# A change to a kernel

A Trainium2 kernel in raw Bass. Each change is traced through the code before it is run; then its result is given, and at the end why.

## The inputs

From the reference program:

~~~python
D_MODEL = 1024
BATCH = 1
SEQ = 256
DEPTH = 2
GRID_W = 64
CTX_LEN = 256
Q_BLOCK = 128
ROPE_BASE = 10000.0
EPS = 1e-6
MLA_HEADS = 8
MLA_NOPE = 64
MLA_ROPE = 32
MLA_QK = MLA_NOPE + MLA_ROPE
MLA_V = 64
MLA_Q_RANK = 384
MLA_KV_RANK = 256
GQA_HEADS = 8
GQA_KV_HEADS = 2
GQA_GROUP = GQA_HEADS // GQA_KV_HEADS
GQA_DIM = 64
FOUR_GROUPS = 4
FOUR_GROUP_DIM = 128
FOUR_WIDTH = FOUR_GROUPS * FOUR_GROUP_DIM
D_FF = 2816
CONV_W = 3
N_BRANCH = 3
KV_COLS = MLA_KV_RANK + MLA_ROPE + 2 * GQA_KV_HEADS * GQA_DIM
Q_COLS = MLA_Q_RANK + GQA_HEADS * GQA_DIM
FOUR_START = KV_COLS + Q_COLS
GATE_START = FOUR_START + FOUR_WIDTH
IN_COLS = GATE_START + N_BRANCH * D_MODEL
A_HEADS = 8
A_HEAD_DIM = 64
A_WIDTH = A_HEADS * A_HEAD_DIM
DILATED_PATTERNS = ((128, 1), (512, 4), (2048, 16))
A_HALF_STEPS = 64
A_BLOCK = 64
REL_BUCKETS = 32
REL_MAX_DISTANCE = 1024
B_HEADS = 4
B_KEY_DIM = 128
B_VAL_DIM = 256
B_K_WIDTH = B_HEADS * B_KEY_DIM
B_V_WIDTH = B_HEADS * B_VAL_DIM
CHUNK = 32
def setup_inputs(seed=0):
    out = dict(first_inputs(seed))
    for name, value in second_inputs(seed + 1).items():
        if name != "x":
            out[name + "_2"] = value
    return out
def setup_inputs(seed=0):
    import zlib
    import numpy as np
    out = dict(_drawn_inputs(seed))
    spreads = {}
    factors = {'ctx': 2.968,
     'b_mod': 3.808,
     'g_norm1': 8.0,
     'g_norm2': 6.056,
     'g_cq': 8.0,
     'g_ckv': 8.0,
     'g_qn_mla': 8.0,
     'g_kn_mla': 8.0,
     'g_qn_gqa': 8.0,
     'g_kn_gqa': 8.0,
     'conv_b': 8.0,
     'gla_gate_up_2': 2.674,
     'gla_gate_bias_2': 7.741,
     'gla_norm_2': 28.764,
     'hgrn_lower_bounds_2': 8.0,
     'hgrn_norm_2': 25.542,
     'rel_bias_2': 8.0}
    for name, (base, spread) in spreads.items():
        noise = np.random.default_rng([zlib.crc32(name.encode()), seed]).standard_normal(out[name].shape)
        drawn = base * np.exp(spread * noise) if base else spread * noise
        out[name] = __import__('jax').numpy.asarray(drawn.astype(out[name].dtype))
    for name, factor in factors.items():
        out[name] = (out[name] * factor).astype(out[name].dtype)
    return out
~~~

## The kernel

This version passes the check below. Parts that the changes do not touch are left out, as marked.

~~~python
from contextlib import ExitStack
import concourse.bass as bass
import numpy as np
from concourse import mybir
F32 = mybir.dt.float32
F32R = mybir.dt.float32r
U32 = mybir.dt.uint32
ALU = mybir.AluOpType
ACT = mybir.ActivationFunctionType
AX = mybir.AxisListType
P = 128
D = 1024
KD = D // P
SEQ = 256
# ... lines 15 to 26 left out
KF = D_FF // P
MOD = 6 * D
MOD_TILES = MOD // P
# ... lines 30 to 36 left out
KM = MIX // P
AT_QA, AT_KA, AT_VA, AT_QB, AT_KB, AT_VB = 0, 512, 1024, 1536, 2048, 2560
AT_LR, AT_GATE_AB = 3584, 3616
C_HEADS, C_DIM = 12, 128
C_WIDTH = C_HEADS * C_DIM
GROUP = 2
C_GROUPS = C_HEADS // GROUP
CHUNK = 32
CHUNKS = SEQ // CHUNK
# ... lines 46 to 53 left out
COLS = 256
CHUNK8 = KD * COLS
DOWN_ROWS = (6, 6, 5, 5)
AFTER_DOWN = tuple(COLS * k for k in DOWN_ROWS[1:] + (KD,))
OUT_ROWS = 6
# ... lines 59 to 71 left out
class Units:
    def __init__(self):
        self.turn, self.made, self.reads = 0, 0, [0] * GEMM_BANKS
        self.loop = None
    def bank(self):
        b = self.turn % GEMM_BANKS
        self.turn += 1
        self.reads[b] += 1
        return b
    def event(self):
        self.made += 1
        return self.made_now()
    def made_now(self):
        return self.made if self.loop is None else self.loop[0] * self.loop[1] + self.made
# ... lines 86 to 93 left out
    def leave(self, times):
        _, events, per, made, reads = self.loop
        assert self.made - made == events and [a - b for a, b in zip(self.reads, reads)] == per
        self.made = made + times * events
        self.reads = [r + times * p for r, p in zip(reads, per)]
        self.loop = None
class Tally:
# ... lines 101 to 110 left out
    def leave(self, times):
        _, per, n = self.loop
# ... lines 113 to 117 left out
    def next(self, loads=1):
# ... lines 119 to 138 left out
def two_block_kernel(nc, a, out):
    ctx = ExitStack()
    with ctx:
        def sb(name, shape, dt=F32):
            return ctx.enter_context(nc.sbuf_tensor(name, shape, dt))
        def sem(name):
            return ctx.enter_context(nc.semaphore(name))
        pb = [ctx.enter_context(nc.psum_tensor(f"bank{i}", [P, 512], F32)) for i in range(8)]
# ... lines 147 to 156 left out
        eps = sb("eps", [P, 4])
# ... lines 158 to 160 left out
        RAW, SPLIT, ACTS, X = (sum(SIZES[:i]) for i in range(4))
# ... lines 162 to 173 left out
        def view(at, *shape):
            return shaped(rows(P, at, int(np.prod(shape))), shape)
# ... lines 176 to 223 left out
        xT = parts("x_turned", ACTS, KD, SEQ)
        sgT = view(ACTS + 4096, KM, SEQ)
        resets = view(ACTS + 7168, 512)
        ones = view(ACTS + 7680, P)
        tri = nc.alloc_sbuf_tensor_at("tri", [P, 2, P], U32, offset=arena_at + 4 * (ACTS + 7840))
# ... lines 229 to 235 stand in the diff
        qbT, kbT = view(X + 17920, 4, SEQ), view(X + 18944, 4, SEQ)
        vb = view(X + 19968, 2, D)
        gate_ab = view(X + 22016, 2, 4, SEQ)
        lrT = rows(2 * GATE_RANK, X + 24064, SEQ)
        up_sb = shaped(rows(2 * GATE_RANK, X + 16384, 2 * 512), (2, 512))
# ... lines 241 to 248 left out
        c_in = [view(X + 17920 + i * 3072, 6, 512) for i in range(2)]
        C_Q, C_K, C_G, C_V = 0, 1, 3, 5
# ... lines 251 to 256 left out
        gemm_done = sem("gemm_done")
# ... lines 258 to 275 left out
        d_ready, exps_ready = sem("d_ready"), sem("exps_ready")
        qe_ready, kd_ready, qd_ready = sem("qe_ready"), sem("kd_ready"), sem("qd_ready")
# ... lines 278 to 289 left out
        def _(pe):
            u = Units()
            ring = Ring(landed)
            fine = Tally(fine_ready)
# ... lines 294 to 302 left out
            def split_weights(k, n, loads=1):
                ring.next(loads)
                p = fine.n % PAIRS
                pe.wait_ge(fine_ready, fine.next())
# ... lines 307 to 313 left out
            def end(mm):
                mm.then_inc(gemm_done, 1)
                u.event()
            def evacuated(reads=None):
                for b in range(GEMM_BANKS):
                    if u.reads[b]:
                        pe.wait_ge(bank_read[b], u.reads_now(b) if reads is None else reads[b])
# ... lines 321 to 465 left out
            def heads_loop(heads, score, value, p_sb, pT_sb, keys_of, scores_read, fill, fills, after):
                base = seen[scores_read].n
                seen[scores_read].next(heads)
                for i in range(heads + 3):
                    if i < heads:
# ... lines 471 to 474 left out
                        nc.tensor.matmul(pb[4 + J % 2][:, 0:keys_of(i)[1] * P], q, k, start=True, stop=True).then_inc(scores_done, 1)
# ... lines 476 to 581 left out
            def ffn_down(l):
                nt = items_of(l)
                made = seen[m_done].n
                with pe.Fori(0, D // COLS) as i:
                    enter_loop(i, nt, 3 + nt, [1] * 4, True)
                    k0, accs = 0, []
                    for part, rows in enumerate(DOWN_ROWS):
                        w = split_weights(rows, COLS)
                        pe.wait_ge(m_done, made + k0 + rows)
# ... lines 591 to 636 left out
            def features():
                w = split_weights(KD, COLS)
                for j in range(2):
                    feature_product(w, KD, j * P, xT, SEQ)
            def tokens():
                w = split_weights(KD, COLS)
                for t in range(2):
                    token_product(xT, t, w, COLS)
            def scan_scores(d):
                e_run, e_q, e_last, e_k, span2, span3 = decay[d]
                older, newer = (0, 1) if d == 0 else (1, 0)
                tiles = [(h, t) for t in range(2) for h in range(GROUP)]
                seen_next(qe_ready)
                ps = begin()
                for j, (h, t) in enumerate(tiles):
                    c = h * SEQ + t * P
                    nc.tensor.matmul(ps[:, j * P:(j + 1) * P], e_k[:, c:c + P], e_q[:, c:c + P], start=True, stop=True,
                                     skip_group_check=True)
                seen_next(kd_ready)
                seen_next(qd_ready)
                for j, (h, t) in enumerate(tiles):
                    c = h * SEQ + t * P
                    for pair in range(2):
                        sk, tq = [CHUNK * (2 * pair + side) for side in (older, newer)]
                        nc.tensor.matmul(ps[sk:sk + CHUNK, j * P + tq:j * P + tq + CHUNK], e_last[:, c + sk:c + sk + CHUNK],
                                         e_run[:, c + tq:c + tq + CHUNK], start=True, stop=True, skip_group_check=True)
                seen_next(span2_ready)
                for j, (h, t) in enumerate(tiles):
                    c = h * SEQ + t * P
                    sk, tq = 64 * older, 64 * newer
                    mm = nc.tensor.matmul(ps[sk:sk + 64, j * P + tq:j * P + tq + 64], span2[:, c + sk:c + sk + 64],
                                          span2[:, c + tq:c + tq + 64], start=True, stop=True, skip_group_check=True)
                end(mm)
                seen_next(span3_ready)
                ps = begin()
                for h in range(GROUP):
                    sk, tq = [h * SEQ + P * side for side in (older, newer)]
                    mm = nc.tensor.matmul(ps[:, h * P:(h + 1) * P], span3[:, sk:sk + P], span3[:, tq:tq + P], start=True, stop=True)
                end(mm)
                return list(u.reads)
# ... lines 677 to 725 left out
            for _ in range(2):
                features()
            evacuated()
            filled = [0]
            def fill():
                features() if filled[0] < 4 else tokens()
                filled[0] += 1
            def turned_out(i):
                if i % HEADS == HEADS - 1:
                    evacuated()
# ... lines 736 to 741 left out
            for _ in range(2):
                features()
            for grp in range(2):
                for d in range(2):
                    scored = scan_scores(d)
                    if grp == 0:
                        features()
                if grp:
                    scan_norm(B_VAL)
                scan_out(B_VAL, vb[:, :, grp * 512:(grp + 1) * 512], pb[6:8], scored)
            scan_norm(B_VAL)
            mixer_out(2 + 2)
            turn_x(X_UPDATES + 1, X_UPDATES + 2)
# ... lines 755 to 775 stand in the diff
            u = Units()
            ring = Ring(landed)
            coarse = Tally(coarse_ready)
            done = Tally(act_done)
            seen = {s: Tally(s) for s in (x_done, h_ready, raw_ready, ssh_ready, max_done, pT_done, mid_ready, lng_ready,
# ... lines 781 to 787 left out
            def take():
                b = u.bank()
                act.wait_ge(gemm_done, u.event())
                return b, pb[b]
            def skip(n=1):
                for _ in range(n):
                    u.bank()
                    u.event()
            def read(ins, b):
                ins.then_inc(bank_read[b], 1)
            def step(ins):
                ins.then_inc(act_done, 1)
                done.next()
            def settle():
                act.wait_ge(act_done, done.now())
            def evacuated():
                for b in range(GEMM_BANKS):
                    if u.reads[b]:
                        act.wait_ge(bank_read[b], u.reads_now(b))
            def seen_next(s, by=1):
                act.wait_ge(s, seen[s].next(by))
# ... lines 809 to 818 stand in the diff
            def coarse_of(dst):
                b, ps = take()
                n = dst.shape[1] * dst.shape[2]
                nc.scalar.copy(dst, ps[:, 0:n].rearrange("p (k t) -> p k t", k=dst.shape[1])).then_inc(act_coarse, 1)
            mod_chunks = [0]
            def mod_chunk(last=False):
                if mod_chunks[0]:
                    skip()
                if not last:
                    ring.next()
                    skip()
                    mod_chunks[0] += 1
            def sqrt_table():
                step(nc.scalar.activation(small[:, 94:95], eps[:, 0:1], ACT.Sqrt))
            def squares_of_x(nt, updates=None):
                for t in range(nt):
                    if updates:
                        act.wait_ge(x_done, updates - nt + t + 1)
                    step(nc.scalar.activation(squares[:, t * D:(t + 1) * D], x_tok[:, t, :], ACT.Square, accum_out=small[:, t:t + 1]))
            def norm(l, second, nt, updates):
# ... lines 839 to 841 left out
                settle()
                nc.scalar.activation(small[:, 4:4 + nt], small[:, 0:nt], ACT.Sqrt, scale=1.0 / D,
                                     bias=eps[:, 0:1]).then_inc(roots_ready, 1)
                if l == second == 0:
                    split(CHUNK8)
                act.wait_ge(mod_ready, 1 if l == second == 0 else 2)
                before = seen[h_ready].n
                for t in range(nt):
# ... lines 850 to 852 left out
                    for k in range(4):
                        m = nc.scalar.activation(affine[:, t % 2, k, :], ps[:, k * P:(k + 1) * P], ACT.Identity,
                                                 scale=mod_gain[:, l, second, k, t // 2:t // 2 + 1],
                                                 bias=mod_t[:, l, 3 * KD * second + k, t // 2:t // 2 + 1])
# ... lines 857 to 883 left out
            def latents(l):
# ... lines 885 to 895 left out
                nc.scalar.activation(small[:, 24:28], small[:, 16:20], ACT.Sqrt, scale=1.0 / KV_RANK,
                                     bias=eps[:, 0:1]).then_inc(roots_ready, 1)
                nc.scalar.activation(small[:, 28:28 + full], small[:, 20:20 + full], ACT.Sqrt, scale=1.0 / Q_RANK,
                                     bias=eps[:, 0:1]).then_inc(roots_ready, 1)
                for t in range(4):
                    b, ps = take()
                    for k in range(2):
                        mm = nc.scalar.activation(latkv[:, k, t * P:(t + 1) * P], ps[:, k * P:(k + 1) * P], ACT.Identity,
                                                  scale=cols[:, 2 * l, T_CKV + k:T_CKV + k + 1])
# ... lines 905 to 907 left out
            def heads_prep(l):
# ... lines 909 to 912 left out
                def roots_of(which, kind):
                    heads, d = (GQA_HEADS_OF[kind], GQA_DIM) if which else (HEADS, MLA_QK)
                    scale, e = (1.0 / d, 0) if kind == "k" else (1.0, 1 + which)
                    seen_next(ssh_ready)
                    nc.scalar.activation(small[:, 16 + 8 * which:16 + 8 * which + heads], small[:, 8 * which:8 * which + heads],
                                         ACT.Sqrt, scale=scale, bias=eps[:, e:e + 1]).then_inc(rsh_ready, 1)
                def turned_mla(kind, t):
                    for h0 in range(0, HEADS, 4):
                        dst = kT[:, h0:h0 + 4, t * P:(t + 1) * P] if kind == "k" else qT[t][:, 0, h0:h0 + 4, :]
# ... lines 922 to 968 left out
            def heads_loop(heads, p_sb, pT_sb, keys_of, s_in, fill, fills, after):
                made = []
                for i in range(heads + 2):
# ... lines 972 to 980 left out
                    if i >= 2:
# ... lines 982 to 984 left out
                        if i >= 4:
                            act.wait_ge(gemm_done, made[i - 4])
                        nc.scalar.copy(pT_sb[:, J % 2, 0:nk], pb[6 + J % 2][:, 0:nk]).then_inc(pT_copied, 1)
# ... lines 988 to 1026 left out
            def ffn_up(l):
                ns = items_of(l) // 2
                n = items_of(l) * P
                def middle(acc, j, c):
                    b, ps = take()
                    nc.scalar.activation(acc[:, j, 0:n], ps[:, 0:n], ACT.Identity,
                                         scale=cols[:, 2 * l, bass.ds(c + T_TAP1, 1)],
                                         bias=cols[:, 2 * l + 1, bass.ds(c + T_CONVB, 1)]).then_inc(conv_mid, 1)
                    return b, u.reads_now(b)
                def pair(f, used):
# ... lines 1037 to 1040 left out
                    for j, (b, v) in enumerate(taps):
                        act.wait_ge(bank_read[b], v)
                        nc.scalar.activation(conv_a[:, j, 0:n], conv_a[:, j, 0:n], ACT.Silu).then_inc(silu_done, 1)
# ... lines 1044 to 1071 left out
            copy_out(cols[:, C_SHEET, 0:2 * KD], n=2 * KD)
            evacuated()
            nc.scalar.activation(sil_c[:, :, :], cols[:, C_SHEET, 0:2 * KD].rearrange("p (s k) -> p k s", s=2),
                                 ACT.Silu).then_inc(silu_ready, 1)
            act.wait_ge(x_loaded, 32)
            squares_of_x(4)
            skip(FIRST_MOD)
            [ring.next() for _ in range(FIRST_MOD)]
            for s in range(C_SHEET):
                copy_out(cols[:, s, 0:SHEET_ROWS[s]], n=SHEET_ROWS[s])
            skip(FIRST_MOD // 2 + 1)
            updates = 0
            for l in range(DEPTH):
# ... lines 1085 to 1090 left out
                if l == 0:
                    mod_chunk(last=True)
                    skip()
                split(SLOT, 3)
# ... lines 1095 to 1098 left out
                norm(l, 1, items_of(l), updates)
                ffn_up(l)
                ffn_down(l)
                updates += 4 * items_of(l)
                seen[y_ready].next(KD)
            def turn_x():
# ... lines 1105 to 1119 stand in the diff
                read(nc.scalar.copy(sT[:, 1, d * GROUP:(d + 1) * GROUP, :],
                                    ps[:, 0:GROUP * P].rearrange("p (h t) -> p h t", h=GROUP)), b)
            exps = [0]
            def exponentials(d, unit):
                run, mid, last, inv = decay[d][0:4]
                seen_next(d_ready, 3)
                n = 5 * exps[0]
# ... lines 1127 to 1133 stand in the diff
                nc.scalar.activation(run, run, ACT.Exp, scale=unit).then_inc(exps_ready, 1)
            def scan_norm(banks, scale):
                seen_next(scan_read)
                act.wait_ge(y_ready, seen[y_ready].n)
                for j, ps in enumerate(banks):
                    step(nc.scalar.activation(osb[:, j * 512:(j + 1) * 512], ps[:, :], ACT.Copy, scale=scale))
                for j, ps in enumerate(banks):
                    m = nc.scalar.activation(osq[:, j * 512:(j + 1) * 512], ps[:, :], ACT.Square, scale=scale)
# ... lines 1142 to 1150 stand in the diff
                    if c > 0:
                        split(OUT_ROWS * COLS)
                    u.event()
                    if c < D // COLS - 1:
                        split(OUT_ROWS * COLS)
                    elif following:
                        split(following)
                    skip(2)
            def layer_norm():
                for t in range(2):
                    seen_next(ln_root)
                    nc.scalar.activation(small[:, 80 + t:81 + t], small[:, 73 + 2 * t:74 + 2 * t], ACT.Sqrt,
                                         bias=eps[:, 3:4]).then_inc(roots_ready, 1)
            turn_x()
            split(CHUNK8)
            copy_out(lrT, 2 * GATE_RANK, SEQ)
            for dst in (qaT, kaT):
                for c in range(2):
                    features(ACT.Copy, lambda j: dst[:, 2 * c + j, :])
            for c in range(2):
                tokens(va[:, :, c * COLS:(c + 1) * COLS])
            skip(2 * B_HEADS)
            for d in range(2):
                features(ACT.Silu, lambda j: sgT[:, 2 * d + j, :])
                if d:
                    seen_next(lng_ready)
                evacuated()
                step(nc.scalar.activation(zt.rearrange("p (h t) -> p h t", h=B_HEADS), gate_ab[:, d, :, :], ACT.Abs))
                settle()
                step(nc.scalar.activation(zt, zt, ACT.Exp, scale=-1.0))
                settle()
                nc.scalar.activation(zt, zt, ACT.Ln, bias=1.0).then_inc(abs_ready, 1)
            filled = [0]
            def fill():
                c = filled[0]
                filled[0] += 1
                if c < 2:
                    features(ACT.Copy, lambda j: qbT[:, 2 * c + j, :], scale=B_KEY ** -0.5)
                elif c < 4:
                    features(ACT.Copy, lambda j: kbT[:, 2 * (c - 2) + j, :])
                else:
                    tokens(vb[:, :, (c - 4) * COLS:(c - 3) * COLS])
            def turned_out(i):
                if i % HEADS == HEADS - 1:
                    skip()
            heads_loop(2 * HEADS, pr2, prT2, lambda i: SEQ, s_sb, fill, AB_FILLS, turned_out)
            for c in range(2, 4):
                features(ACT.Silu, lambda j: sgT[:, 2 * c + j, :])
            exponentials(0, 1.0 / 16.0)
            seen[y_ready].next(2)
            for grp in range(2):
                for d in range(2):
                    scan_scores(d)
                    if (grp, d) != (1, 1):
                        exponentials(1 - d, 1.0 / 16.0)
                    if grp == 0:
                        features(ACT.Silu, lambda j: sgT[:, 2 * (4 + d) + j, :], following=OUT_ROWS * COLS if d else CHUNK8)
                if grp == 1:
                    split(OUT_ROWS * COLS)
                    scan_root(B_VAL)
                scan_norm(pb[6:8], 1.0)
            scan_root(B_VAL)
            mixer_out(CHUNK8)
            layer_norm()
            act.wait_ge(lb_diff, 1)
            nc.scalar.activation(lbv[:, 1, :], lbv[:, 0, :], ACT.Sigmoid).then_inc(lb_ready, 1)
            turn_x()
            def input_half(g, which):
                return lambda j: c_in[g % 2][:, which, j * SEQ:(j + 1) * SEQ]
            def log_gates(g):
# ... lines 1221 to 1258 stand in the diff
        def _(dve):
            u = Units()
            done = Tally(dve_done)
            coarse = Tally(coarse_ready)
            slots = [0]
# ... lines 1264 to 1266 left out
            def take():
                b = u.bank()
                dve.wait_ge(gemm_done, u.event())
                return b, pb[b]
            def skip(n=1):
                for _ in range(n):
                    u.bank()
                    u.event()
            def read(ins, b):
                ins.then_inc(bank_read[b], 1)
            def step(ins):
                ins.then_inc(dve_done, 1)
                done.next()
            def settle():
                dve.wait_ge(dve_done, done.now())
            def link(ins):
                step(ins)
                settle()
            def evacuated():
                for b in range(GEMM_BANKS):
                    if u.reads[b]:
                        dve.wait_ge(bank_read[b], u.reads_now(b))
            def seen_next(s, by=1):
                dve.wait_ge(s, seen[s].next(by))
            def copy_out(dst, m=P, n=512):
                b, ps = take()
                read(nc.vector.tensor_copy(dst, ps[0:m, 0:n]), b)
            def fine(size):
                s, p = slots[0] % RING, coarse.n % PAIRS
                slots[0] += 1
                dve.wait_ge(coarse_ready, coarse.next())
                nc.vector.tensor_tensor(w_fi[:, p, 0:size], raw_w[:, s, 0:size], w_co[:, p, 0:size].bitcast(F32),
                                        ALU.subtract).then_inc(fine_ready, 1)
# ... lines 1300 to 1311 left out
            def made(unit):
                dve.wait_ge(gemm_done, unit[1])
                return unit[0], pb[unit[0]]
            def mod_out(unit, l, c, n):
                b, ps = made(unit)
                at = slice(2 * c, 2 * (c + n))
                bias = cols[:, 5, l * MOD_TILES + 2 * c:l * MOD_TILES + 2 * (c + n)]
                bias = bias.rearrange("p (m s) -> p m s", s=1).to_broadcast([P, 2 * n, 2])
# ... lines 1320 to 1341 left out
            def norm(l, second, nt):
# ... lines 1343 to 1345 left out
                for t in range(nt):
                    if t >= 2:
                        dve.wait_ge(gemm_done, used[t - 2])
# ... lines 1349 to 1390 left out
            def latents(l):
# ... lines 1392 to 1408 left out
                for t in range(4):
                    if t >= 2:
                        dve.wait_ge(gemm_done, used[t - 2])
# ... lines 1412 to 1425 left out
            def heads_prep(l):
# ... lines 1427 to 1433 left out
                def finish(which, kind, t):
# ... lines 1435 to 1452 left out
                    if t < 2:
                        link(m)
                        half = rope.shape[3]
                        part = out[:, :, d - 2 * half:d].rearrange("p h (f e) -> p h f e", f=2)
# ... lines 1457 to 1476 left out
                chunk = None
                for s, (kind, t) in enumerate(tiles):
# ... lines 1479 to 1493 left out
                    if chunks:
                        mod_chunk(chunks[0])
                        chunk = chunks[1]
# ... lines 1497 to 1542 left out
            def merge(l):
                n = items_of(l) * P
                with dve.Fori(0, KD // 2) as i:
# ... lines 1546 to 1548 left out
                    for f in range(2):
# ... lines 1550 to 1558 left out
                        for br in range(3):
                            b, ps = take()
                            dve.wait_ge(bank_read[sigmoids[br][0]], sigmoids[br][1])
                            dst = tmp[:, br - 1, 0:n] if br else y
# ... lines 1563 to 1571 left out
            def add_to_x(use, t, c, s, b, ps, k):
                gates, pieces = gate_b[use], piece[use]
# ... lines 1574 to 1643 left out
            for b in range(GEMM_BANKS):
                nc.vector.memset(pb[b][:, 0:COLS], 0.0).then_inc(banks_cleared, 1)
# ... lines 1646 to 1664 left out
            for l in range(DEPTH):
# ... lines 1666 to 1679 left out
                fine(SLOT)
# ... lines 1681 to 1690 left out
            step(nc.vector.memset(ones, 1.0))
            link(nc.vector.memset(resets, 1.0))
            step(nc.vector.memset(resets.rearrange("p (c t) -> p c t", t=CHUNK)[:, :, 0:1], 0.0))
# ... lines 1694 to 1697 left out
            def chunk(following=CHUNK8, units=2):
                fine(following)
                skip(units)
            scans = [0]
            def decays(d, g):
                run, mid, last = decay[d][0:3]
                scans[0] += 1
                if d == 0:
                    link(nc.vector.tensor_tensor_scan(run, resets, g, 0.0, ALU.mult, ALU.add))
                else:
                    link(nc.vector.tensor_tensor_scan(run[:, ::-1], resets, g[:, ::-1], 0.0, ALU.mult, ALU.add))
                rv, mv, lv = [v.rearrange("p (c t) -> p c t", t=CHUNK) for v in (run, mid, last)]
                ref, end = (CHUNK // 2 - 1, CHUNK - 1) if d == 0 else (CHUNK // 2, 0)
                shape = [P, GROUP * CHUNKS, CHUNK]
# ... lines 1712 to 1719 stand in the diff
                step(nc.vector.tensor_copy(near[:, :, 0:8:4], total[:, :, 1:6:4]))
                step(nc.vector.tensor_copy(near[:, :, 3:8:4], total[:, :, 2:7:4]))
                settle()
                nc.vector.tensor_tensor(far[:, :, 0:8:7], far[:, :, 1:7:5], total[:, :, 1:7:5], ALU.add).then_inc(d_ready, 1)
            def factors(d, scan, q, k):
                run, mid, last, inv, span2, _ = decay[d]
                dve.wait_ge(exps_ready, 5 * scan + 4)
                step(nc.vector.tensor_tensor(mid, mid, q, ALU.mult))
                nc.vector.tensor_tensor(inv, inv, k, ALU.mult).then_inc(qe_ready, 1)
                near = spans[d][:, 0, :].rearrange("p (a c) -> p a c", c=4)
                for src, half in ((last, d), (run, 1 - d)):
                    seen_next(kd_ready if src is last else qd_ready)
                    o, i = [v.rearrange("p (a c t) -> p a c t", c=4, t=CHUNK)[:, :, 2 * half:2 * half + 2, :] for v in (span2, src)]
                    by = near[:, :, 2 * half:2 * half + 2].rearrange("p a (c o) -> p a c o", o=1).to_broadcast([P, 2 * GROUP, 2, CHUNK])
                    m = nc.vector.tensor_tensor(o, i, by, ALU.mult)
                    if src is last:
                        step(m)
                m.then_inc(span2_ready, 1)
            masked = []
            def scan_scores(d):
                b, ps = take()
                if masked:
                    dve.wait_ge(bank_read[masked[-1][0]], masked[-1][1])
                masked.append((b, u.reads_now(b)))
                mask = tri[:, d, :].rearrange("p (o t) -> p o t", o=1).to_broadcast([P, 2 * GROUP, P])
                read(nc.vector.copy_predicated(sT[:, 0, :, :], mask, ps[:, :].rearrange("p (k t) -> p k t", k=2 * GROUP)), b)
                made(later())
            def roots():
                b = u.bank()
                u.event()
                return b, u.reads_now(b)
            def scan_norm(V, f0, gain0, gates, root):
                nv = V // P
                units = GROUP * nv
                dve.wait_ge(bank_read[root[0]], root[1])
# ... lines 1755 to 1786 left out
            def layer_norm(l):
                settle()
                dve.wait_ge(ln_loaded, 32 * (l + 1))
                for t in range(2):
                    nc.vector.bn_aggr(small[:, 72 + 2 * t:74 + 2 * t], small[:, 16 + 12 * t:28 + 12 * t]).then_inc(ln_root, 1)
                    seen_next(roots_ready)
                    link(nc.vector.reciprocal(small[:, 82 + t:83 + t], small[:, 80 + t:81 + t]))
                    xs = x_tok[:, t, :]
                    link(nc.vector.tensor_scalar(xs, xs, small[:, 72 + 2 * t:73 + 2 * t], small[:, 82 + t:83 + t],
                                                 ALU.subtract, ALU.mult))
                    link(nc.vector.tensor_tensor(xs, xs, lnb[:, 0, :], ALU.mult))
                    nc.vector.tensor_tensor(xs, xs, lnb[:, 1, :], ALU.add).then_inc(x_done, 1)
            turn_x()
            chunk(units=1)
            for _ in range(6):
                chunk()
            for d in range(2):
                for h in range(B_HEADS):
                    b, ps = take()
                    at = T_GATE_BIAS + d * B_HEADS + h
                    read(nc.vector.tensor_scalar(gate_ab[:, d, h, :], ps[:, 0:SEQ], cols[:, 4, at:at + 1], None, ALU.add), b)
            for d in range(2):
                chunk()
# ... lines 1810 to 1814 left out
            def turned_out(i):
                if i % HEADS < HEADS - 1:
                    return
                at = slice(i // HEADS * P, (i // HEADS + 1) * P)
                b, ps = take()
                read(nc.vector.tensor_tensor(ya, ps[:, :].rearrange("p (k t) -> p k t", k=4), sgT[:, 0:4, at], ALU.mult), b)
                dve.wait_ge(bank_read[b], u.reads_now(b))
# ... lines 1822 to 1828 stand in the diff
            for _ in range(2):
                chunk()
            def flat(v):
                return v.rearrange("p h t -> p (h t)")
            def heads_of(v, scan):
                grp = scan // 2
                return flat(v[:, 2 * grp:2 * grp + 2, :])
            def ab_norm(grp, root):
                scan_norm(B_VAL, 4 + 4 * grp, T_GLA + 4 * grp, sgT[:, 4 + 4 * grp:8 + 4 * grp, :], root)
# ... lines 1838 to 1841 left out
            for scan in range(4):
# ... lines 1843 to 1845 left out
                scan_scores(d)
                if scan == 3:
                    fine(OUT_ROWS * COLS)
                    ab_norm(0, roots())
# ... lines 1850 to 1853 left out
                if grp == 0:
                    chunk(OUT_ROWS * COLS if d else CHUNK8)
            root = roots()
            ab_norm(1, root)
            mixer_out(CHUNK8)
# ... lines 1859 to 1862 left out
            link(nc.vector.tensor_scalar(lbv[:, 2, :], lbv[:, 1, :], -1.0, 1.0, ALU.mult, ALU.add))
            turn_x()
            def forget(g):
                c = c_in[g % 2]
                evacuated()
                for d in range(2):
                    for h in range(GROUP):
                        hd, at = GROUP * g + h, slice(h * SEQ, (h + 1) * SEQ)
                        step(nc.vector.tensor_scalar(c[:, C_G + d, at], c[:, C_K + d, at], lbv[:, 2, hd:hd + 1],
                                                     lbv[:, 1, hd:hd + 1], ALU.mult, ALU.add))
                    settle()
                    nc.vector.tensor_scalar(c[:, C_K + d, :], c[:, C_G + d, :], -1.0, 1.0, ALU.mult, ALU.add).then_inc(f_ready, 1)
            def c_decays(g, d):
                dve.wait_ge(gate_ready, 2 * g + d + 1)
                decays(d, c_in[g % 2][:, C_G + d, :])
            def c_factors(g, d):
                factors(d, 4 + 2 * g + d, c_in[g % 2][:, C_Q, :], c_in[g % 2][:, C_K + d, :])
            def c_norm(g, root):
                scan_norm(C_DIM, 2 * g, T_HGRN + 2 * g, sgT[:, 2 * (g % 2):2 * (g % 2) + 2, :], root)
# ... lines 1882 to 1918 stand in the diff
        def _(pool):
            loads = [0]
            def load(dst, src):
                pool.dma_start(dst, src).then_inc(loaded, 16)
                loads[0] += 1
            def rows(sheet, at, ap, n):
                load(sheets[at:at + n, sheet, :], ap.rearrange("(k p) -> k p", p=P))
# ... lines 1926 to 1939 left out
            load(onehot_sb, a["c_onehot"])
            load(rel_sb, a["rel_bias_2"])
            load(lncount_sb, a["c_lncount"])
            load(dft_d[:, :, :], a["c_dft_d"].rearrange("p (s n) -> p s n", s=2))
            load(rope_m[:, :, :, :], a["c_rope_m"].rearrange("(t p) (s n) -> p t s n", p=P, s=2))
            load(rope_g[:, :, :, :], a["c_rope_g"].rearrange("(t p) (s n) -> p t s n", p=P, s=2))
            for l in range(DEPTH):
                for at, name, n in ((0, "g_qn_mla", 96), (96, "g_kn_mla", 96), (192, "g_qn_gqa", 64), (256, "g_kn_gqa", 64)):
                    load(g_rows[:, l, at:at + n], row_bcast(a[name], l * n, n))
            assert loads[0] == OTHER_LOADS, loads
            updates = 0
            heads = 0
            for l in range(DEPTH):
# ... lines 1953 to 1958 left out
                pool.wait_ge(gemm_done, projected[l])
# ... lines 1960 to 1968 left out
                def gates(use):
# ... lines 1970 to 1976 left out
                made = KF * l
# ... lines 1978 to 1981 left out
                def fine(f):
                    nc.gpsimd.tensor_tensor(mid(mT_parts[1], f), mid(mT, f), mid(mT_parts[0], f).bitcast(F32),
                                            ALU.subtract).then_inc(m_done, 1)
                pool.wait_ge(mid_ready, made + 2)
                coarse(0)
                with pool.Fori(0, KF - 1) as i:
                    pool.wait_ge(mid_coarse, i + (made + 1))
                    pool.wait_ge(mid_ready, i + (made + 3))
                    coarse(i + 1)
                    fine(i)
                pool.wait_ge(mid_coarse, made + KF)
# ... lines 1993 to 2009 left out
            def scan(d, q, k):
                run, _, last, _, _, span3 = decay[d]
                pool.wait_ge(exps_ready, 5 * n_scans[0] + 2)
                nc.gpsimd.tensor_tensor(last, last, k, ALU.mult).then_inc(kd_ready, 1)
                pool.wait_ge(exps_ready, 5 * n_scans[0] + 5)
                nc.gpsimd.tensor_tensor(run, run, q, ALU.mult).then_inc(qd_ready, 1)
                n_scans[0] += 1
                far = spans[d][:, 1, :].rearrange("p (h c) -> p h c", h=GROUP)
# ... lines 2018 to 2037 left out
        def _(sp):
            n = [0]
            kinds = {"mm": gemm_done, "fine": fine_ready}
            def load(pieces):
                if n[0] >= RING:
                    kind, v = slot_release[n[0] - RING]
                    sp.wait_ge(kinds[kind], v)
                fill(n[0] % RING, pieces)
                n[0] += 1
# ... lines 2047 to 2068 left out
            for l in range(DEPTH):
# ... lines 2070 to 2084 left out
                load([w_o[:, 0:3, 0:COLS], w_o[:, 3:6, 0:COLS], w_o[:, 6:8, 0:COLS]])
# ... lines 2086 to 2088 left out
                for j in range(2):
                    at = times * 2 * COLS + j * D_FF
                    load([w_up[:, :, at:at + COLS]])
                rows = np.cumsum((0,) + DOWN_ROWS).tolist()
                stream(D // COLS, 4, lambda i, j: [w_down[:, rows[j]:rows[j + 1], bass.ds(i * COLS, COLS)]])
            def out_weights(w):
                for c in range(0, D, COLS):
                    for part in range(2):
                        load([w[:, OUT_ROWS * part:OUT_ROWS * (part + 1), c:c + COLS]])
            w_ab = kview(a["w_in_ab_2"][0])
            load([w_ab[:, :, AT_LR:AT_LR + P]])
            chunks(w_ab, AT_QA, AT_QB)
            chunks(w_ab, AT_GATE_AB, AT_GATE_AB + A_WIDTH)
            chunks(w_ab, AT_QB, AT_LR)
# ... lines 2103 to 2112 stand in the diff
    f = np.float32
    tok = np.arange(SEQ)
    ang = 2 * np.pi * np.outer(tok, tok) / SEQ
    norm = 1.0 / np.sqrt(SEQ * P)
    dft_l = np.concatenate([np.cos(ang), np.sin(ang)], 1) * norm
    lane = np.arange(P)
# ... lines 2119 to 2163 left out
~~~

## The check

Each version is built for the chip and then run in the instruction-level simulator with its race detector on. The run must end, and the outputs must be finite and agree with the reference within bounds. A version can fail by a data race, a semaphore race, a deadlock, NaN or inf, wrong values, a read of memory that it has not written, or a refusal by the build. The simulator fills memory that was never written with NaN and refuses most reads of bytes that still belong to an earlier tile.

## Change 1, to the kernel above

~~~diff
--- before.py
+++ after.py
@@ -229,7 +229,8 @@
         y2T = parts("mixed", X, KM, SEQ)
         decay = [[view(X + 6144 + (6 * d + j) * 512, 512) for j in range(6)] for d in range(2)]
         sT = view(X + 12288, 2, 2 * GROUP, P)
-        spans = [view(X + 13312 + d * 2 * GROUP * CHUNKS, 2, GROUP * CHUNKS) for d in range(2)]
+        totals, spans = [[view(X + 13312 + (2 * e + d) * 2 * GROUP * CHUNKS, 2, GROUP * CHUNKS) for d in range(2)]
+                         for e in range(2)]
         osb = view(X + 15360, D)
         osq = view(X + 16384, D)
         rsd = view(X + 17408, 512)
@@ -755,21 +756,24 @@
             for _ in range(3):
                 features()
             tokens()
-            features()
+            for _ in range(3):
+                features()
             for g in range(C_GROUPS):
                 v = c_in[g % 2][:, C_V, :].rearrange("p (t n) -> p t n", t=2)
-                more = g + 1 < C_GROUPS
+                more, gates = g + 1 < C_GROUPS, g + 2 < C_GROUPS
                 for d in range(2):
                     scored = scan_scores(d)
-                    if more:
-                        features()
+                if more:
+                    features()
                 scan_out(C_DIM, v, [pb[6 + g % 2]], scored)
                 if more:
-                    features()
+                    tokens()
                 scan_norm(C_DIM)
                 if more:
-                    tokens()
                     features()
+                if gates:
+                    for _ in range(2):
+                        features()
             mixer_out(C_GROUPS)
         @block.scalar
         def _(act):
@@ -809,10 +813,10 @@
             def copy_out(dst, m=P, n=512):
                 b, ps = take()
                 read(nc.scalar.copy(dst, ps[0:m, 0:n]), b)
-            def split(size, loads=1):
+            def split(size, loads=1, ahead=0):
                 s, v = ring.next(loads)
                 act.wait_ge(landed[s], v)
-                act.wait_ge(gemm_done, u.made_now())
+                act.wait_ge(gemm_done, u.made_now() + ahead)
                 p = coarse.n % PAIRS
                 nc.scalar.copy(w_co[:, p, 0:size], raw_w[:, s, 0:size]).then_inc(coarse_ready, 1)
                 coarse.next()
@@ -1105,15 +1109,19 @@
                 for t in range(2):
                     for half in range(2):
                         coarse_of(xT[0][:, 4 * half:4 * half + 4, t * P:(t + 1) * P])
-            def features(func, dst, scale=1.0, following=CHUNK8):
-                split(following)
+            def features_out(func, dst, scale=1.0):
                 for j in range(2):
                     b, ps = take()
                     read(nc.scalar.activation(dst(j), ps[:, 0:SEQ], func, scale=scale), b)
+            def features(func, dst, scale=1.0, following=CHUNK8):
+                split(following)
+                features_out(func, dst, scale)
+            def tokens_out(dst):
+                for t in range(2):
+                    copy_out(dst[:, t, :], n=COLS)
             def tokens(dst):
                 split(CHUNK8)
-                for t in range(2):
-                    copy_out(dst[:, t, :], n=COLS)
+                tokens_out(dst)
             def scan_scores(d):
                 skip()
                 b, ps = take()
@@ -1127,7 +1135,7 @@
                 exps[0] += 1
                 nc.scalar.activation(inv, mid, ACT.Exp, scale=-unit).then_inc(exps_ready, 1)
                 nc.scalar.activation(last, last, ACT.Exp, scale=unit).then_inc(exps_ready, 1)
-                nc.scalar.activation(spans[d], spans[d], ACT.Exp, scale=unit).then_inc(exps_ready, 1)
+                nc.scalar.activation(spans[d], totals[d], ACT.Exp, scale=unit).then_inc(exps_ready, 1)
                 act.wait_ge(exps_ready, n + 1)
                 nc.scalar.activation(mid, mid, ACT.Exp, scale=unit).then_inc(exps_ready, 1)
                 act.wait_ge(exps_ready, n + 3)
@@ -1142,9 +1150,10 @@
                     if j < len(banks) - 1:
                         step(m)
                 m.then_inc(o_sq, 1)
-            def scan_root(V):
-                b, ps = take()
-                read(nc.scalar.activation(rsd, ps[:, :], ACT.Sqrt, scale=1.0 / V, bias=eps[:, 3:4]), b)
+            def scan_root(V, unit=None):
+                b, made = unit or (u.bank(), u.event())
+                act.wait_ge(gemm_done, made)
+                read(nc.scalar.activation(rsd, pb[b][:, :], ACT.Sqrt, scale=1.0 / V, bias=eps[:, 3:4]), b)
                 seen[y_ready].next()
             def mixer_out(following):
                 for c in range(D // COLS):
@@ -1221,38 +1230,46 @@
                 for d in range(2):
                     seen_next(f_ready)
                     nc.scalar.activation(c_in[g % 2][:, C_G + d, :], c_in[g % 2][:, C_G + d, :], ACT.Ln).then_inc(gate_ready, 1)
-            def out_gate(g, following=CHUNK8):
-                features(ACT.Silu, lambda j: sgT[:, 2 * (g % 2) + j, :], following=following)
+            def out_gate(g):
+                return lambda j: sgT[:, 2 * (g % 2) + j, :]
             def values(g):
-                tokens(c_in[g % 2][:, C_V, :].rearrange("p (t n) -> p t n", t=2))
+                return c_in[g % 2][:, C_V, :].rearrange("p (t n) -> p t n", t=2)
             for d in range(2):
                 features(ACT.Sigmoid, input_half(0, C_K + d))
             features(ACT.Silu, input_half(0, C_Q))
             log_gates(0)
-            values(0)
-            out_gate(0)
+            tokens(values(0))
             exponentials(0, 1.0)
             exponentials(1, 1.0)
+            features(ACT.Silu, out_gate(0))
+            for d in range(2):
+                features(ACT.Sigmoid, input_half(1, C_K + d))
+            log_gates(1)
             for g in range(C_GROUPS):
-                more = g + 1 < C_GROUPS
-                scan_scores(0)
+                more, gates = g + 1 < C_GROUPS, g + 2 < C_GROUPS
+                for d in range(2):
+                    scan_scores(d)
                 if more:
-                    features(ACT.Sigmoid, input_half(g + 1, C_K))
-                scan_scores(1)
-                if more:
-                    features(ACT.Sigmoid, input_half(g + 1, C_K + 1))
+                    split(CHUNK8)
+                    exponentials(0, 1.0)
+                    exponentials(1, 1.0)
+                    split(CHUNK8, ahead=2)
+                    features_out(ACT.Silu, input_half(g + 1, C_Q))
                 else:
                     split(OUT_ROWS * COLS)
                 scan_norm([pb[6 + g % 2]], C_DIM ** -0.5)
                 if more:
-                    features(ACT.Silu, input_half(g + 1, C_Q))
-                scan_root(C_DIM)
-                if more:
-                    values(g + 1)
-                    log_gates(g + 1)
-                    exponentials(0, 1.0)
-                    out_gate(g + 1, CHUNK8 if g + 2 < C_GROUPS else OUT_ROWS * COLS)
-                    exponentials(1, 1.0)
+                    tokens_out(values(g + 1))
+                    split(CHUNK8 if gates else OUT_ROWS * COLS)
+                    root = u.bank(), u.event()
+                    features_out(ACT.Silu, out_gate(g + 1))
+                    scan_root(C_DIM, root)
+                else:
+                    scan_root(C_DIM)
+                if gates:
+                    for d in range(2):
+                        features(ACT.Sigmoid, input_half(g + 2, C_K + d))
+                    log_gates(g + 2)
             mixer_out(None)
             layer_norm()
         @block.vector
@@ -1712,8 +1729,7 @@
                 nc.vector.tensor_tensor(lv, rv[:, :, end:end + 1].to_broadcast(shape), rv, ALU.subtract).then_inc(d_ready, 1)
                 nc.vector.tensor_tensor(mv, rv, rv[:, :, ref:ref + 1].to_broadcast(shape), ALU.subtract).then_inc(d_ready, 1)
                 total = rv[:, :, end].rearrange("p (h c) -> p h c", h=GROUP)
-                near, far = [spans[d][:, k, :].rearrange("p (h c) -> p h c", h=GROUP) for k in range(2)]
-                step(nc.vector.memset(spans[d], 0.0))
+                near, far = [totals[d][:, k, :].rearrange("p (h c) -> p h c", h=GROUP) for k in range(2)]
                 settle()
                 step(nc.vector.tensor_tensor(far[:, :, 1:7:5], total[:, :, 2:6:3], total[:, :, 3:5], ALU.add))
                 step(nc.vector.tensor_copy(far[:, :, 2:6:3], total[:, :, 3:5]))
@@ -1822,7 +1838,10 @@
                 split_here([v[:, 0:4, at] for v in y2T], ya).then_inc(y_ready, 1)
             heads_loop(2 * HEADS, lambda i: SEQ, lambda i: oa[:, i // HEADS, i % HEADS * 64:i % HEADS * 64 + 64],
                        lambda i: biasH[:, i // HEADS, i % HEADS, ::-1], chunk, AB_FILLS, turned_out)
-            link(nc.vector.memset(sT[:, 0, :, :], 0.0))
+            step(nc.vector.memset(sT[:, 0, :, :], 0.0))
+            for d in range(2):
+                step(nc.vector.memset(totals[d], 0.0))
+            settle()
             dve.wait_ge(lng_ready, 2)
             dve.wait_ge(tri_loaded, 16)
             settle()
@@ -1882,37 +1901,42 @@
             for _ in range(2):
                 chunk()
             forget(0)
-            for _ in range(3):
-                chunk()
-            evacuated()
+            chunk()
             c_decays(0, 0)
+            chunk()
             c_decays(0, 1)
             c_factors(0, 0)
             c_factors(0, 1)
+            for _ in range(3):
+                chunk()
+            forget(1)
             for g in range(C_GROUPS):
-                more = g + 1 < C_GROUPS
-                scan_scores(0)
+                more, gates = g + 1 < C_GROUPS, g + 2 < C_GROUPS
+                for d in range(2):
+                    scan_scores(d)
                 if more:
-                    chunk()
-                scan_scores(1)
-                if more:
+                    c_decays(g + 1, 0)
+                    fine(CHUNK8)
+                    c_decays(g + 1, 1)
+                    skip(2)
+                    fine(CHUNK8)
+                    evacuated()
+                    c_factors(g + 1, 0)
+                    c_factors(g + 1, 1)
+                    skip(2)
+                    root = roots()
+                    skip(2)
+                    fine(CHUNK8 if gates else OUT_ROWS * COLS)
+                else:
+                    fine(OUT_ROWS * COLS)
+                    root = roots()
+                if gates:
                     fine(CHUNK8)
                     skip(2)
-                    fine(CHUNK8)
-                    forget(g + 1)
-                    skip(2)
-                    root = roots()
+                c_norm(g, root)
+                if gates:
                     chunk()
-                    c_decays(g + 1, 0)
-                    c_decays(g + 1, 1)
-                    c_norm(g, root)
-                    evacuated()
-                    chunk(CHUNK8 if g + 2 < C_GROUPS else OUT_ROWS * COLS)
-                    c_factors(g + 1, 0)
-                    c_factors(g + 1, 1)
-                else:
-                    fine(OUT_ROWS * COLS)
-                    c_norm(g, roots())
+                    forget(g + 2)
             mixer_out(None)
             layer_norm(1)
         @block.gpsimd
@@ -2103,10 +2127,13 @@
             chunks(w_ab, AT_GATE_AB + A_WIDTH, AT_GATE_AB + MIX)
             out_weights(kview(a["w_out_ab_2"][0]))
             w_c = kview(a["w_in_c_2"][0])
+            early, late = (1, 2), (0, 3, 4)
+            order = [(part, 0) for part in early]
             for g in range(C_GROUPS):
-                for part in (1, 2, 0, 3, 4):
-                    at = part * C_WIDTH + g * COLS
-                    load([w_c[:, :, at:at + COLS]])
+                order += [(part, g) for part in late] + [(part, g + 1) for part in early if g + 1 < C_GROUPS]
+            for part, g in order:
+                at = part * C_WIDTH + g * COLS
+                load([w_c[:, :, at:at + COLS]])
             out_weights(kview(a["w_out_c_2"][0]))
             assert n[0] == len(slot_release), (n[0], len(slot_release))
 def constants():
~~~

### Trace

1. Hunks in order.
   - Views: `totals` and `spans` at X+13312 + 32·(2e+d).
   - PE C part: three more `features()` before the loop, and a new unit order in it.
   - ACT `split`: gains `ahead`, which alters its `gemm_done` target.
   - ACT `features`/`tokens`: split into weight part and `_out` part.
   - ACT exponentials: read `totals[d]`, write `spans[d]`.
   - ACT `scan_root`: takes an optional unit.
   - ACT C sequence: `exponentials` move ahead of the next group's C_Q features.
   - DVE `decays`: writes `totals`, and its memset is removed.
   - DVE after `heads_loop`: memset of `totals`.
   - DVE C sequence: `evacuated()` moved, `forget` two groups ahead.
   - SP: load order.
   - The gpsimd block has no hunk.

2. Space. Each view is 2·16 = 32 floats, so the four occupy X+13312, 13344, 13376 and 13408, ending at 13440. sT (2·4·128 = 1024) ends at 13312 and osb starts at 15360. e=0 is totals, e=1 is spans. Lines 236 to 248 are partly left out, so other views in 13376 to 13440 cannot be listed. Nothing printed overlaps these bytes in the scan phase.

3. Does `totals` hold zeros where `decays` does not write? near receives chunks 0,4 and 3,7; far receives 1,6, 2,5, then 0,7. Near 1,2,5,6 and far 3,4 stay at the memset zero, since exp now writes `spans`, not `totals`. Written entries are assigned afresh by ADD or copy, never accumulated. The memset precedes the first `decays` with `settle()`. The values are right.

4. Write after read on `totals[d]` and the decay buffers: `c_decays(g+1, d)` follows both DVE `scan_scores` of g. The first DVE wait there is `take()`, the second is `made(later())`; `later` is left out, but its place matches the span3 unit. PE reached those units after `qe_ready`, `kd_ready`, `qd_ready`, `span2_ready`, `span3_ready`, hence after the exp reads that fed them. Old readers of run, mid, last and spans are finished.

5. PE against ACT and DVE unit counts for a middle trip, g = 1.
   - PE: scores 2+2, C_Q 2, values 2, norm 1, gate 2, K features 2+2.
   - ACT: scan_scores 2+2, `features_out` 2, `tokens_out` 2, `root = u.bank(), u.event()`, gate 2, two `features` 4.
   - DVE: 4, `skip(2)`, `skip(2)`, `roots()`, `skip(2)`, `skip(2)`, `chunk()` 2.
   All three give 15 in the same order. The last trip gives 4 + 1 on each.

6. Weight chunks for g = 0. ACT splits: C_Q(1), values(1), gate(1), K0(2), K1(2). SP order after the first K pair: parts 0,3,4 of group 0, parts 1,2 of group 1, then 0,3,4 of group 1, 1,2 of group 2. The lists match, and the prologue K0, K1, Q, V, gate, K0(1), K1(1) matches the first seven loads.

7. Can `ahead=2` deadlock? The second split waits for both C_Q units. PE needs `fine` of the first chunk; DVE issues it after `c_decays(g+1, 0)`, which needs only `gate_ready` from the earlier `log_gates(g+1)`. ACT issued the first split before its `exponentials`. The `d_ready` of d=1 comes after that `fine` on DVE, and nothing there waits on `exponentials(1)`. ACT then passes the split and reads the banks; DVE's `evacuated()` follows. No cycle in the printed lines.

8. Now who orders C_Q with its readers? In the prologue ACT does `features(ACT.Silu, input_half(0, C_Q))` before `exponentials(0, 1.0)`. ACT is strict FIFO, as the Trainium skill says of its queue, and the kernel marks groups by their last instruction, so `exps_ready` covers C_Q of group 0.

9. In the loop at g = 0 the order on ACT is `exponentials(0, 1.0)`, `exponentials(1, 1.0)`, `split(CHUNK8, ahead=2)`, `features_out(ACT.Silu, input_half(g + 1, C_Q))`. The C_Q of group 1 is therefore written after all ten `exps_ready` increments of its scans. DVE reads C_Q in `tensor_tensor(mid, mid, q, ALU.mult)`. Before it stands `evacuated()`, after `skip(2)` has counted the two C_Q units, so it waits for both `bank_read` increments of those activations. The DVE read is covered.

10. Pool also reads q: `pool.wait_ge(exps_ready, 5 * n_scans[0] + 5)` then `nc.gpsimd.tensor_tensor(run, run, q, ALU.mult)`. The scans of group 1 have numbers 6 and 7, as `factors(d, 4 + 2 * g + d, ...)` shows on DVE. For scan 6 the wait is `exps_ready` ≥ 35. The 35th increment is `activation(run, run, ACT.Exp, scale=unit).then_inc(exps_ready, 1)` of `exponentials(0)`, before ACT even starts `exponentials(1)`. Nothing in that wait includes the later Silu.

11. Could another wait on Pool close it? The earlier one in `scan` is `exps_ready` ≥ 5·6+2 = 32, also too early. DVE's `evacuated()` holds DVE only; `qe_ready` and `span2_ready` go to PE. Pool's previous scan, 5, belongs to group 0 and supplies `span3_ready` before these exponentials. Lines 2018 to 2037, which hold the tail and the calls, are left out and unaltered. In the old order, C_Q features came before `exponentials` on ACT, so no extra wait was needed there.

12. Scan 6 as executed: c_in[1] C_Q (X+20992) has had no group 1 value. Pool passes 35 and reads it while ACT still has five Exp, a weight copy and two Silu evacuations to do. The read of q and the Silu write are unordered, and the usual schedule puts the read first, with old arena data. The arena bytes there were vb's, so stale finite data is likelier than unwritten memory.

13. Remaining places. k on Pool: `forget` writes C_K, then `f_ready`, Ln, `gate_ready`, decays, `d_ready` and exp order it. sgT of g+1 is rewritten after ACT's `scan_norm` waits `y_ready` of group g−1. Values of g+1 overwrite the buffer after scan_out of g−1. The `rsd` write is ordered the same way. These hold.

14. Weighing: the Pool read of C_Q is met in the first loop trip and recurs each group. Wrong values would follow in the output, but the detector should name the unordered pair first. The forecast is a data race, unless an omitted Pool wait orders C_Q.

Verdict before the run: it fails with a data race (chance of passing: 13 in 100).

### Result

The version failed with a data race.

~~~text
RaceCondition: Single-core race (core 0)
WRITE(region3) without proper synchronization with prior op READ(region3) which is Pool instruction #197, but this WRITE is only synchronized with Pool instructions through #195.
Prior Instruction I-16909 :  PL TensorTensor wait:S[exps_ready]>=35 out=[dt.float32@region3_set+6144:[[24576, 128], [1, 512]]] in=[dt.float32@region3_set+6144:[[24576, 128], [1, 512]], dt.float32@region3_set+20992:[[24576, 128], [1, 512]]] op=AluOpType.mult  update:S[qd_ready]++1
Current Instruction I-12650 : ACT Activation wait:S[gemm_done]>=787 out=[dt.float32@region3_set+20992:[[24576, 128], [1, 256]]] in=[dt.float32@bank0_set:[[512, 128], [1, 256]], 0, 1, 0] func=ActivationFunctionType.Silu  update:S[bank_read0]++1
~~~

## Trying a fix

Step 10 found this fault: prior Pool TensorTensor, `exps_ready` >= 35, reads +20992; current ACT Silu, `gemm_done` >= 787, writes it. Pool needs a wait covering C_Q; DVE's `qe_ready` follows `evacuated()`, while moving C_Q ahead of the exponentials would undo the change.

~~~diff
--- before.py
+++ after.py
@@ -2037,4 +2037,5 @@
                 nc.gpsimd.tensor_tensor(last, last, k, ALU.mult).then_inc(kd_ready, 1)
                 pool.wait_ge(exps_ready, 5 * n_scans[0] + 5)
+                pool.wait_ge(qe_ready, n_scans[0] + 1)
                 nc.gpsimd.tensor_tensor(run, run, q, ALU.mult).then_inc(qd_ready, 1)
                 n_scans[0] += 1
~~~

Each `factors` raises `qe_ready` once, so scan 6 waits for 7, raised after `evacuated()` counted both C_Q reads. `kd_ready` still precedes the new wait, and DVE raises `qe_ready` before it waits for `kd_ready` or `qd_ready`, so no cycle appears. The main risks are a left-out AB call that orders scans otherwise, and a second race in later trips that the first one hid. Chance of passing: 85 in 100.

The patched version passed the check.

The run confirms that the new wait ends the race with no deadlock or second fault (not run on a chip). It cures the fault but orders more than needed: in every scan Pool's `run` multiply follows DVE's two, though scans 0 to 5 needed no extra wait. The AB count rested on left-out calls. "would undo the change" is too broad: only that reordering would go.

## Why change 1 failed

The deciding rule is that a wait covers only work ordered before the increments that it counts. Before the change the C_Q features preceded `exponentials(0, 1.0)` on ACT, whose queue the Trainium skill calls strict FIFO, so `exps_ready` covered q. A chip would be exposed to the same fault (not run): the skill calls unsynchronised engine access a real hazard, and Pool could multiply by stale q.

The trace in hindsight. The forecast was right. Steps 10 to 12 decided it.

Step 1 is false in "three more `features()` before the loop": the hunk turns one call after `tokens()` into three, so two are added.

Step 6 is false in "ACT splits: C_Q(1), values(1), gate(1), K0(2), K1(2)". Each split prepares the following chunk, so the g = 0 trip splits values(1), gate(1), K0(2), K1(2), C_Q(2). The load order still matches.

Step 7 is false in "PE needs `fine` of the first chunk": C_Q(1) got its `fine` in the last `chunk()` before `forget(1)`, and the loop's first `fine` serves values(1). No cycle follows either way, and the patched version ran to its end.

Step 4 is false in "the second is `made(later())`": by the C part `masked` is not empty, so a wait on `bank_read` stands between `take()` and `made(later())`. Its conclusion does not change.

Step 4 leaned on the unseen `later`, and step 11 on omitted Pool lines; the failing run settles that no omitted Pool wait ordered C_Q.

To carry over. When a producer is moved later on its engine, list every reader of that buffer and check that some wait before each one, directly or through other engines, counts an increment that comes only once the moved write is done; here DVE's `evacuated()` covered only DVE, while Pool relied on `exps_ready`.
